# A change to a kernel

A Trainium2 kernel in Tile for eight cores. Each change is traced through the code before it is run; then its result is given, and at the end why.

## The reference

~~~python
import math
import jax, jax.numpy as jnp
from jax import lax
import numpy as np
D_MODEL = 1024
BATCH = 1
SEQ = 256
DEPTH = 2
CONV_WIDTH = D_MODEL // 2
CONV_HEAD_DIM = 64
N_CONV_HEADS = CONV_WIDTH // CONV_HEAD_DIM
CONV_K = 3
SSM_WIDTH = D_MODEL - CONV_WIDTH
SSM_GROUP = 16
SSM_GROUPS = SSM_WIDTH // SSM_GROUP
SSM_STATE = 64
MIX_WIDTH = CONV_WIDTH + SSM_WIDTH
IN_COLS = 3 * CONV_WIDTH + SSM_WIDTH
D_FF = ((8 * D_MODEL // 3 + 127) // 128) * 128
PLE_DIM = 256
EPS = 1e-6
DT_MIN = 1e-3
DT_MAX = 1e-1
kernel_name = "hymba_style_conv_s5_macaron_trunk"
def rmsnorm(x, g):
    xf = x.astype(jnp.float32)
    xf = xf * lax.rsqrt(jnp.mean(xf * xf, axis=-1, keepdims=True) + EPS)
    return (xf * g.astype(jnp.float32)).astype(x.dtype)
def swiglu(u, w_gate, w_up, w_down):
    return (jax.nn.silu(u @ w_gate) * (u @ w_up)) @ w_down
def short_conv_group(z_b, z_c, z_v, conv_w, conv_b):
    v = z_c * z_v
    rhs = conv_w.astype(v.dtype)[:, None, :]
    y = lax.conv_general_dilated(
        v, rhs, window_strides=(1,), padding=[(CONV_K - 1, 0)],
        dimension_numbers=("NWC", "WIO", "NWC"), feature_group_count=CONV_WIDTH)
    return z_b * (y + conv_b.astype(v.dtype))
def s5_group(u_s, A_re, A_im, B_re, B_im, C_re, C_im, D, log_dt, glu_w, glu_b):
    f32 = jnp.float32
    bsz, L, _ = u_s.shape
    u = u_s.astype(f32).reshape(bsz, L, SSM_GROUPS, SSM_GROUP)
    ar, ai = A_re.astype(f32), A_im.astype(f32)
    dt = jnp.exp(log_dt.astype(f32))[:, None]
    mag = jnp.exp(ar * dt)
    ph = ai * dt
    lb_re, lb_im = mag * jnp.cos(ph), mag * jnp.sin(ph)
    nr, ni = lb_re - 1.0, lb_im
    den = ar * ar + ai * ai
    f_re = (nr * ar + ni * ai) / den
    f_im = (ni * ar - nr * ai) / den
    br, bi = B_re.astype(f32), B_im.astype(f32)
    bb_re = f_re[..., None] * br - f_im[..., None] * bi
    bb_im = f_re[..., None] * bi + f_im[..., None] * br
    bu_re = jnp.einsum("blgh,gph->blgp", u, bb_re)
    bu_im = jnp.einsum("blgh,gph->blgp", u, bb_im)
    a_re = jnp.broadcast_to(lb_re[None, None], (1, L, SSM_GROUPS, SSM_STATE))
    a_im = jnp.broadcast_to(lb_im[None, None], (1, L, SSM_GROUPS, SSM_STATE))
    def combine(e1, e2):
        a1r, a1i, b1r, b1i = e1
        a2r, a2i, b2r, b2i = e2
        return (a1r * a2r - a1i * a2i,
                a1r * a2i + a1i * a2r,
                a2r * b1r - a2i * b1i + b2r,
                a2r * b1i + a2i * b1r + b2i)
    _, _, h_re, h_im = lax.associative_scan(combine, (a_re, a_im, bu_re, bu_im), axis=1)
    y = (jnp.einsum("blgp,ghp->blgh", h_re, C_re.astype(f32))
         - jnp.einsum("blgp,ghp->blgh", h_im, C_im.astype(f32))
         + D.astype(f32) * u)
    y = y.reshape(bsz, L, SSM_WIDTH)
    zg = jax.nn.gelu(y)
    out = zg * jax.nn.sigmoid(zg @ glu_w.astype(f32) + glu_b.astype(f32))
    return out.astype(u_s.dtype)
def setup_float32(seed: int = 0) -> dict:
    key = jax.random.key(0)
    ks = iter(jax.random.split(key, 40))
    nrm = lambda shape, s: jax.random.normal(next(ks), shape, jnp.float32) * s
    gain = lambda shape: 1.0 + nrm(shape, 0.02)
    n = jnp.arange(SSM_STATE, dtype=jnp.float32)
    log_dt = jax.random.uniform(next(ks), (DEPTH, SSM_GROUPS), jnp.float32,
                                math.log(DT_MIN), math.log(DT_MAX))
    return {
        "x": nrm((BATCH, SEQ, D_MODEL), 1.0),
        "p": nrm((DEPTH, BATCH, SEQ, PLE_DIM), 1.0),
        "ffn1_norm": gain((DEPTH, D_MODEL)),
        "ffn1_w_gate": nrm((DEPTH, D_MODEL, D_FF), D_MODEL ** -0.5),
        "ffn1_w_up": nrm((DEPTH, D_MODEL, D_FF), D_MODEL ** -0.5),
        "ffn1_w_down": nrm((DEPTH, D_FF, D_MODEL), D_FF ** -0.5),
        "mix_norm": gain((DEPTH, D_MODEL)),
        "w_in": nrm((DEPTH, D_MODEL, IN_COLS), D_MODEL ** -0.5),
        "conv_w": nrm((DEPTH, CONV_K, CONV_WIDTH), CONV_K ** -0.5),
        "conv_b": nrm((DEPTH, CONV_WIDTH), 0.02),
        "ssm_A_re": -0.5 + nrm((DEPTH, SSM_GROUPS, SSM_STATE), 0.01),
        "ssm_A_im": math.pi * n + nrm((DEPTH, SSM_GROUPS, SSM_STATE), 0.01),
        "ssm_B_re": nrm((DEPTH, SSM_GROUPS, SSM_STATE, SSM_GROUP), (2 * SSM_GROUP) ** -0.5),
        "ssm_B_im": nrm((DEPTH, SSM_GROUPS, SSM_STATE, SSM_GROUP), (2 * SSM_GROUP) ** -0.5),
        "ssm_C_re": nrm((DEPTH, SSM_GROUPS, SSM_GROUP, SSM_STATE), (2 * SSM_STATE) ** -0.5),
        "ssm_C_im": nrm((DEPTH, SSM_GROUPS, SSM_GROUP, SSM_STATE), (2 * SSM_STATE) ** -0.5),
        "ssm_D": nrm((DEPTH, SSM_GROUPS, SSM_GROUP), 1.0),
        "ssm_log_dt": log_dt,
        "glu_w": nrm((DEPTH, SSM_WIDTH, SSM_WIDTH), SSM_WIDTH ** -0.5),
        "glu_b": nrm((DEPTH, SSM_WIDTH), 0.02),
        "conv_out_norm": gain((DEPTH, CONV_WIDTH)),
        "ssm_out_norm": gain((DEPTH, SSM_WIDTH)),
        "w_out": nrm((DEPTH, MIX_WIDTH, D_MODEL), MIX_WIDTH ** -0.5),
        "ffn2_norm": gain((DEPTH, D_MODEL)),
        "ffn2_w_gate": nrm((DEPTH, D_MODEL, D_FF), D_MODEL ** -0.5),
        "ffn2_w_up": nrm((DEPTH, D_MODEL, D_FF), D_MODEL ** -0.5),
        "ffn2_w_down": nrm((DEPTH, D_FF, D_MODEL), D_FF ** -0.5),
        "ple_norm": gain((DEPTH, D_MODEL)),
        "ple_w_gate": nrm((DEPTH, D_MODEL, D_MODEL), D_MODEL ** -0.5),
        "ple_w_proj": nrm((DEPTH, PLE_DIM, D_MODEL), PLE_DIM ** -0.5),
        "final_norm": gain((D_MODEL,)),
    }
def reference_float32(x, p, ffn1_norm, ffn1_w_gate, ffn1_w_up, ffn1_w_down, mix_norm, w_in,
              conv_w, conv_b, ssm_A_re, ssm_A_im, ssm_B_re, ssm_B_im, ssm_C_re, ssm_C_im,
              ssm_D, ssm_log_dt, glu_w, glu_b, conv_out_norm, ssm_out_norm, w_out,
              ffn2_norm, ffn2_w_gate, ffn2_w_up, ffn2_w_down, ple_norm, ple_w_gate,
              ple_w_proj, final_norm):
    h = x
    for i in range(DEPTH):
        h = h + 0.5 * swiglu(rmsnorm(h, ffn1_norm[i]), ffn1_w_gate[i], ffn1_w_up[i], ffn1_w_down[i])
        z = rmsnorm(h, mix_norm[i]) @ w_in[i]
        z_b = z[..., :CONV_WIDTH]
        z_c = z[..., CONV_WIDTH:2 * CONV_WIDTH]
        z_v = z[..., 2 * CONV_WIDTH:3 * CONV_WIDTH]
        z_s = z[..., 3 * CONV_WIDTH:]
        y_a = short_conv_group(z_b, z_c, z_v, conv_w[i], conv_b[i])
        y_s = s5_group(z_s, ssm_A_re[i], ssm_A_im[i], ssm_B_re[i], ssm_B_im[i],
                       ssm_C_re[i], ssm_C_im[i], ssm_D[i], ssm_log_dt[i], glu_w[i], glu_b[i])
        y = jnp.concatenate([rmsnorm(y_a, conv_out_norm[i]), rmsnorm(y_s, ssm_out_norm[i])], axis=-1)
        h = h + y @ w_out[i]
        h = h + 0.5 * swiglu(rmsnorm(h, ffn2_norm[i]), ffn2_w_gate[i], ffn2_w_up[i], ffn2_w_down[i])
        gate = jax.nn.sigmoid(rmsnorm(h, ple_norm[i]) @ ple_w_gate[i])
        h = h + (p[i] @ ple_w_proj[i]) * gate
    return rmsnorm(h, final_norm)
_drawn_inputs = setup_float32
def setup_float32(seed=0):
    import zlib
    import numpy as np
    out = dict(_drawn_inputs(seed))
    spreads = {}
    factors = {'ffn1_norm': 4.585,
     'conv_b': 4.423,
     'ssm_A_re': 200.0,
     'glu_b': 8.0,
     'conv_out_norm': 19.386,
     'ssm_out_norm': 18.548,
     'ffn2_norm': 7.444,
     'ple_norm': 200.0,
     'final_norm': 21.328,
     'ssm_A_im': 29.952,
     'ssm_B_re': 40.648,
     'ssm_B_im': 41.416,
     'ssm_C_re': 40.936,
     'ssm_C_im': 41.152,
     'ssm_log_dt': 33.232}
    for name, (base, spread) in spreads.items():
        noise = np.random.default_rng([zlib.crc32(name.encode()), seed]).standard_normal(out[name].shape)
        drawn = base * np.exp(spread * noise) if base else spread * noise
        out[name] = __import__('jax').numpy.asarray(drawn.astype(out[name].dtype))
    for name, factor in factors.items():
        out[name] = (out[name] * factor).astype(out[name].dtype)
    return out
def setup_inputs():
    return {k: jnp.asarray(v).astype(jnp.bfloat16) for k, v in setup_float32(0).items()}
def reference(**inputs):
    out = reference_float32(**{k: v.astype(jnp.float32) for k, v in inputs.items()})
    return jax.tree.map(lambda v: v.astype(jnp.bfloat16), out)
~~~

## The kernel

This version passes the check below. Parts that the changes do not touch are left out, as marked.

~~~python
import math
from concourse import mybir
import concourse.bass as bass
BF = mybir.dt.bfloat16
F32 = mybir.dt.float32
I32 = mybir.dt.int32
ALU = mybir.AluOpType
ACTF = mybir.ActivationFunctionType
GROUPS = [list(range(8))]
NG = 2
T = 256
TG = T // NG
L = TG // 8
NC = TG // 4
EPS = 1e-6
RT = 3.8930613786490805e37
RC = -0.3125 * math.sqrt(RT)
RK = RC * math.sqrt(1024.0)
RM = RC * math.sqrt(512.0)
CORES = ("core_a", "core_b", "hbm")
def input_shard_spec():
    col = (None, None, CORES)
    return {
        "ffn1_w_gate": col, "ffn1_w_up": col, "ffn1_w_down": (None, CORES, None),
        "ffn2_w_gate": col, "ffn2_w_up": col, "ffn2_w_down": (None, CORES, None),
        "ssm_A_re": (None, CORES, None), "ssm_A_im": (None, CORES, None),
        "ssm_B_re": (None, CORES, None, None), "ssm_B_im": (None, CORES, None, None),
        "ssm_C_re": (None, CORES, None, None), "ssm_C_im": (None, CORES, None, None),
        "ssm_D": (None, CORES, None), "ssm_log_dt": (None, CORES),
        "conv_w": (None, None, CORES), "conv_b": (None, CORES),
    }
def bc(ap, axis, n):
    a = ap.unsqueeze(axis)
    shape = list(a.shape)
    shape[axis] = n
    return a.to_broadcast(shape)
class View:
    def __init__(self, root, shape, ops, dtype):
        self.root, self.shape, self.ops, self.dtype = root, tuple(shape), ops, dtype
    def _with(self, shape, op, dtype=None):
        return View(self.root, shape, self.ops + (op,), dtype or self.dtype)
    def __getitem__(self, ix):
        ix = ix if isinstance(ix, tuple) else (ix,)
        shape = []
        for n, j in enumerate(self.shape):
            if n >= len(ix):
                shape.append(j)
            elif isinstance(ix[n], slice):
                shape.append(len(range(*ix[n].indices(j))))
        return self._with(shape, lambda a: a[ix])
    def rearrange(self, pat, **sizes):
        left, right = [[t for t in x.replace("(", " ( ").replace(")", " ) ").split()] for x in pat.split("->")]
        def groups(toks):
            res, cur = [], None
            for t in toks:
                if t == "(":
                    cur = []
                elif t == ")":
                    res.append(cur)
                    cur = None
                elif cur is not None:
                    cur.append(t)
                else:
                    res.append([t])
            return res
        sz = dict(sizes)
        for names, n in zip(groups(left), self.shape):
            known = 1
            for x in names:
                known *= sz.get(x, 1)
            for x in names:
                if x not in sz:
                    sz[x] = n // known
        shape = []
        for names in groups(right):
            n = 1
            for x in names:
                n *= sz[x]
            shape.append(n)
        return self._with(shape, lambda a: a.rearrange(pat, **sizes))
    def unsqueeze(self, axis):
        shape = list(self.shape)
        shape.insert(axis, 1)
        return self._with(shape, lambda a: a.unsqueeze(axis))
    def to_broadcast(self, shape):
        return self._with(shape, lambda a: a.to_broadcast(shape))
    def bitcast(self, dt):
        return self._with(self.shape, lambda a: a.bitcast(dt), dt)
    def get(self):
        a = self.root.get()
        for op in self.ops:
            a = op(a)
        return a
class Root:
    def __init__(self, make, name, tag, bufs):
        self.make, self.name, self.tag, self.bufs, self.tile = make, name, tag, bufs, None
    def get(self):
        if self.tile is None:
            self.tile = self.make()
        return self.tile
class Pool:
    def __init__(self, pool, name, bufs):
        self.pool, self.name, self.bufs, self.count = pool, name, bufs, 0
    def tile(self, shape, dt, name, tag=None):
        self.count += 1
        kw = {"tag": tag} if tag else {}
        root = Root(lambda: self.pool.tile(shape, dt, name=name, **kw), "%s.%s.%d" % (self.name, name, self.count),
                    self.name + "." + (tag or name), self.bufs)
        return View(root, shape, (), dt)
class Fixed:
    def __init__(self, tile, name):
        self.t, self.name, self.tag, self.bufs = tile, name, "fixed." + name, 1
    def get(self):
        return self.t
def real(x):
    return x.get() if isinstance(x, View) else x
class Planner:
    class Eng:
        def __init__(self, plan, name, real):
            self.plan, self.name, self.real = plan, name, real
        def __getattr__(self, op):
            real = getattr(self.real, op)
            def call(*a, **k):
                self.plan.add(self.name, op, real, a, k)
            return call
    def __init__(self):
        self.tasks = []
        self.writers, self.readers, self.avail = {}, {}, {}
        self.last_pe = None
        self.filler, self.fill_time, self.pe_end = None, 0.115, 14.0
    @staticmethod
    def free(ap):
        n = 1
        for d in list(ap.shape)[1:]:
            n *= d
        return n
    def brk(self):
        self.last_pe = None
    def new_task(self, eng):
        t = dict(i=len(self.tasks), eng=eng, dur=0.0, lat=0.13, fns=[], deps=set(), tiles={}, at=0.0)
        self.tasks.append(t)
        return t
    def touch(self, t, outs_, ins_):
        for ap in ins_:
            n = ap.root.name
            t["tiles"][n] = ap.root
            t["deps"].update(self.writers.get(n, ()))
            t["at"] = max(t["at"], self.avail.get(n, 0.0))
            self.readers.setdefault(n, set()).add(t["i"])
        for ap in outs_:
            n = ap.root.name
            t["tiles"][n] = ap.root
            t["deps"].update(self.readers.get(n, ()))
            if t["eng"] == "PE":
                t["deps"].update(self.writers.get(n, ()))
            self.writers.setdefault(n, set()).add(t["i"])
        t["deps"].discard(t["i"])
    def add(self, eng, op, fn, a, k):
        aps = [x for x in list(a) + list(k.values()) if isinstance(x, View)]
        out = k["out"] if "out" in k else a[0]
        ins_ = [x for x in aps if x is not out]
        if eng == "PE":
            key = out.root.name
            if self.last_pe is None or self.last_pe[0] != key:
                self.last_pe = (key, self.new_task("PE"))
            t = self.last_pe[1]
            n = self.free(a[2] if op == "matmul" else out)
            t["dur"] += max(0.028, n / 2200.0)
            t["lat"] = 0.2
        else:
            t = self.new_task(eng)
            n = max(self.free(x) for x in [out] + ins_[:1])
            if eng == "V":
                half = op == "tensor_tensor" and all(x.dtype == BF for x in [out] + ins_)
                t["dur"] = 0.07 + n / (1920.0 if half else 960.0)
            else:
                t["dur"] = 0.095 + n / 1300.0
        self.touch(t, [out], ins_)
        t["fns"].append(lambda: fn(*[real(x) for x in a], **{q: real(x) for q, x in k.items()}))
    def special(self, eng, dur, lat, outs_, ins_, fn):
        t = self.new_task(eng)
        t["dur"], t["lat"] = dur, lat
        self.touch(t, outs_, ins_)
        t["fns"].append(fn)
    def run(self, t0):
# ... lines 186 to 195 left out
            for n in t["tiles"]:
# ... lines 197 to 202 left out
        while cand:
# ... lines 204 to 208 left out
                for n, tl in t["tiles"].items():
# ... lines 210 to 226 left out
            for n, tl in t["tiles"].items():
# ... lines 228 to 231 left out
            if t["eng"] == "PE" and self.filler:
                for _ in range(int((st - self.pe_end) * 0.7 / self.fill_time)):
                    self.filler()
                self.pe_end = end
            for f in t["fns"]:
                f()
            for n, tl in t["tiles"].items():
                left[n] -= 1
                if left[n] == 0:
# ... lines 241 to 247 left out
def kernel(tc, ins, outs):
    nc = tc.nc
    out = outs[0]
    V, S, P, PE, SP = nc.vector, nc.scalar, nc.gpsimd, nc.tensor, nc.sync
    pid = SP.partition_id()
    from contextlib import ExitStack
    with ExitStack() as es:
        cst = es.enter_context(tc.sbuf_pool(name="cst", bufs=1))
        wff = es.enter_context(tc.sbuf_pool(name="wff", bufs=2))
        wmx = es.enter_context(tc.sbuf_pool(name="wmx", bufs=2))
        act = es.enter_context(tc.sbuf_pool(name="act", bufs=2))
        prep = es.enter_context(tc.sbuf_pool(name="prep", bufs=1))
        mm = es.enter_context(tc.psum_pool(name="mm", bufs=3))
        sm = es.enter_context(tc.psum_pool(name="sm", bufs=1))
        rp = Pool(es.enter_context(tc.psum_pool(name="rp", bufs=2)), "rp", 2)
        smr = sm
        sm = Pool(sm, "sm", 1)
        mm = Pool(mm, "mm", 3)
        AVAIL = {}
        xrow = cst.tile([32, 1024], BF, name="xrow")
        for g in range(NG):
            SP.dma_start(out=xrow[g * L:(g + 1) * L, :], in_=ins["x"][0, bass.ds(pid * L + g * TG, L), :])
        g1row = cst.tile([8, 128], BF, name="g1row")
        SP.dma_start(out=g1row[:], in_=ins["ffn1_norm"][0, :].rearrange("(k p) -> k p", p=128))
        ident = cst.tile([128, 128], BF, name="ident")
# ... lines 273 to 275 left out
        ones = cst.tile([128, 128], BF, name="ones")
        V.memset(ones[:], 1.0)
        rowsA = prep.tile([32, 128], BF, name="rowsA")
        V.memset(rowsA[:], 0.0)
        vt = {}
        clk = [13.2]
        def arrives(t, nbytes):
            clk[0] += nbytes / 330e3
            AVAIL[id(t)] = clk[0] + 1.7
        SSM = {}
        def load_ssm(E, l):
            rowsS = prep.tile([4, 128], BF, name="rowsS%d" % l)
            Bt = prep.tile([128, 2, 2, 16], BF, name="Bt%d" % l)
            Cn = prep.tile([64, 2, 64], BF, name="Cn%d" % l)
            E.dma_start(out=rowsS[0:2, :], in_=ins["ssm_A_re"][l].rearrange("(s g) p -> s (g p)", g=2))
            E.dma_start(out=rowsS[2:4, :], in_=ins["ssm_A_im"][l].rearrange("(s g) p -> s (g p)", g=2))
            for i, nm in enumerate(("ssm_B_re", "ssm_B_im")):
                E.dma_start(out=Bt[:, i], in_=ins[nm][l].rearrange("(s g) p h -> (g p) s h", g=2))
            for i, nm in enumerate(("ssm_C_re", "ssm_C_im")):
                E.dma_start(out=Cn[:, i], in_=ins[nm][l].rearrange("g h p -> (g h) p"))
            if l == 0:
                AVAIL.update({id(rowsS): 13.2, id(Bt): 14.2, id(Cn): 15.2})
            else:
                arrives(Bt, 500000)
                AVAIL.update({id(x): clk[0] + 2 for x in (rowsS, Bt, Cn)})
            SSM[l] = (rowsS, Bt, Cn)
        ldt = prep.tile([4, 2], BF, name="ldt")
        ldtb = prep.tile([4, 2, 64], BF, name="ldtb")
        P.dma_start(out=ldt[:], in_=ins["ssm_log_dt"][:, :].rearrange("l (s g) -> (l s) g", g=2))
        load_ssm(P, 0)
        AVAIL[id(ldt)] = 12.9
# ... lines 307 to 312 left out
        def load_ffn(l, nm):
            wg = wff.tile([128, 8, 352], BF, name="wg")
            wu = wff.tile([128, 8, 352], BF, name="wu")
            wd = wff.tile([128, 3, 1024], BF, name="wd")
            sg = ins[nm + "_w_gate"][l].rearrange("(k p) f -> p k f", p=128)
            su = ins[nm + "_w_up"][l].rearrange("(k p) f -> p k f", p=128)
            sd = ins[nm + "_w_down"][l]
            for w, src in ((wg, sg), (wu, su)):
                for k in range(0, 8, 4):
                    for pa, pb in ((0, 43), (43, 86), (86, 128)):
                        SP.dma_start(out=w[pa:pb, k:k + 4, :], in_=src[pa:pb, k:k + 4, :])
            for c in range(0, 1024, 512):
                for k in range(2):
                    SP.dma_start(out=wd[:, k, c:c + 512], in_=sd[k * 128:(k + 1) * 128, c:c + 512])
                SP.dma_start(out=wd[0:96, 2, c:c + 512], in_=sd[256:352, c:c + 512])
            arrives(wg, 1024 * 352 * 2)
            arrives(wu, 1024 * 352 * 2)
            arrives(wd, 1024 * 352 * 2)
            Wd[(l, nm)] = (wg, wu, wd)
        load_ffn(0, "ffn1")
        rowsB = prep.tile([128, 128], BF, name="rowsB")
        V.memset(rowsB[:], 0.0)
        RB = {}
        r = 0
        for nm in ("ffn1_norm", "ffn2_norm", "ple_norm"):
            SP.dma_start(out=rowsB[r:r + 16, :], in_=ins[nm][:, :].rearrange("l (k p) -> (l k) p", p=128))
            RB[nm] = r
            r += 16
        SP.dma_start(out=rowsB[r:r + 8, :], in_=ins["final_norm"][:].rearrange("(k p) -> k p", p=128))
        RB["final"] = r
        r += 8
        SP.dma_start(out=rowsB[r:r + 16, 0:64], in_=ins["conv_out_norm"][:, :].rearrange("l (k p) -> (l k) p", p=64))
        SP.dma_start(out=rowsB[r:r + 16, 64:128], in_=ins["ssm_out_norm"][:, :].rearrange("l (k p) -> (l k) p", p=64))
        RB["mixn"] = r
        r += 16
        AVAIL[id(rowsB)] = clk[0] + 4
        def load_mix(l):
            win = wmx.tile([128, 8, 4, 64], BF, name="win")
            for dj, sj in enumerate((3, 1, 0, 2)):
                for k in (0, 4):
                    SP.dma_start(out=win[:, k:k + 4, dj, :],
                                 in_=ins["w_in"][l, k * 128:k * 128 + 512, bass.ds(pid * 64 + sj * 512, 64)].rearrange(
                                     "(k p) c -> p k c", p=128))
            glu = wmx.tile([128, 8, 512], BF, name="glu")
            gsrc = ins["glu_w"][l].rearrange("(r p) n -> p r n", p=64)
            for rr in range(0, 8, 2):
                SP.dma_start(out=glu[64:128, rr:rr + 2, :], in_=gsrc[:, rr:rr + 2, :])
            gb = wmx.tile([128, 512], BF, name="gb")
            V.memset(gb[64:128], 0.0)
            SP.dma_start(out=gb[64:65, :], in_=ins["glu_b"][l:l + 1, :])
            wo = wmx.tile([128, 8, 1024], BF, name="wo", tag="big")
            for rr in range(8):
                for b in range(2):
                    SP.dma_start(out=wo[b * 64:(b + 1) * 64, rr, :],
                                 in_=ins["w_out"][l, b * 512 + rr * 64:b * 512 + rr * 64 + 64, :])
            arrives(win, 2 * 1024 * 256 * 2)
            arrives(glu, 512 * 512 * 2)
            arrives(wo, 1024 * 1024 * 2)
            Wd[(l, "mix")] = (win, glu, gb, wo)
        def load_ple(l):
            wpg = wmx.tile([128, 8, 1024], BF, name="wpg", tag="big")
# ... lines 374 to 377 left out
            wpp = wmx.tile([128, 2, 1024], BF, name="wpp")
# ... lines 379 to 385 left out
        prow = prep.tile([64, 256], BF, name="prow")
        for g in range(NG):
            SP.dma_start(out=prow[g * 2 * L:(g + 1) * 2 * L, :], in_=ins["p"][:, 0, bass.ds(pid * L + g * TG, L), :])
        AVAIL[id(prow)] = clk[0] + 5
        load_mix(0)
        load_ffn(0, "ffn2")
        load_ssm(SP, 1)
        load_ple(0)
        load_ffn(1, "ffn1")
# ... lines 395 to 397 left out
        ones2 = cst.tile([128, 128], BF, name="ones2")
# ... lines 399 to 401 left out
        e0 = cst.tile([128, 32], BF, name="e0")
        V.memset(e0[64:128], 0.0)
        V.memset(e0[64:65, :], 2.0)
        halfpi = cst.tile([128, 1], F32, name="halfpi")
        V.memset(halfpi[:], math.pi / 2)
        epsr = cst.tile([128, 32], BF, name="epsr")
        epsm = cst.tile([128, 32], BF, name="epsm")
# ... lines 409 to 415 left out
        CE = [cst.tile([128, 2, 5, 2, 64], BF, name="CE%d" % l) for l in range(2)]
        BE = [prep.tile([128, 2, 4, 2, 64], BF, name="BE%d" % l) for l in range(2)]
        WB = [[cst.tile([64, 4, 2, 128], BF, name="WB%d%d" % (l, q_)) for q_ in range(2)] for l in range(2)]
        KW = [cst.tile([64, 4, 64], BF, name="KW%d" % l) for l in range(2)]
        CW = [cst.tile([128, 3, 64], BF, name="CW%d" % l) for l in range(2)]
        V.memset(CE[0][:], 0.0)
        V.memset(BE[0][:], 0.0)
        nidx = cst.tile([128, 8], F32, name="nidx")
# ... lines 424 to 426 left out
        for g in range(NG):
            for l in range(2):
                v = cst.tile([128, TG + 2], BF, name="v%d_%d" % (g, l))
                V.memset(v[64:128, 0:2], 0.0)
                vt[(l, g)] = v
        dumm = cst.tile([1, 1], F32, name="dumm")
        V.memset(dumm[:], 0.0)
        dumo = cst.tile([1, 1], F32, name="dumo")
        zeros = cst.tile([128, 256], BF, name="zeros")
        V.memset(zeros[:], 0.0)
        W0 = cst.tile([128, 1], F32, name="W0")
        V.memset(W0[:], 0.0)
        ci = prep.tile([128, 65], F32, name="ci")
        P.iota(ci[:], [[1, 65]], base=0, channel_multiplier=0, allow_small_or_imprecise_dtypes=True)
        plan = Planner()
        V, S, PE = (plan.Eng(plan, n, e) for n, e in (("V", V), ("S", S), ("PE", PE)))
        names = {}
        def wrap(t, shape, dt):
            names[id(t)] = len(names)
            v = View(Fixed(t, "fix%d" % len(names)), shape, (), dt)
            if id(t) in AVAIL:
                plan.avail[v.root.name] = AVAIL[id(t)]
            return v
        def wrapa(t):
            return wrap(t, [int(x) for x in t.shape], t.dtype)
        ident, ones, ones2, e0, halfpi, epsr, epsm, zeros, nidx, W0, dumm, dumo, xrow, g1row, rowsA, rowsB, prow, ldt, ldtb = [
            wrapa(t) for t in (ident, ones, ones2, e0, halfpi, epsr, epsm, zeros, nidx, W0, dumm, dumo, xrow, g1row, rowsA, rowsB, prow, ldt, ldtb)]
        CE, BE, KW, CW = [[wrapa(t) for t in x] for x in (CE, BE, KW, CW)]
        WB = [[wrapa(t) for t in x] for x in WB]
        Wd = {q: tuple(wrapa(t) for t in x) for q, x in Wd.items()}
        SSM = {q: tuple(wrapa(t) for t in x) for q, x in SSM.items()}
# ... lines 458 to 460 left out
        bank = smr.tile([128, 512], F32, name="bank")
        SS = [View(Fixed(bank[:, g * L:(g + 1) * L], "ss%d" % g), (128, L), (), F32) for g in range(NG)]
        h = []
        pt = sm.tile([128, 8, 32], BF, name="tp", tag="yc")
        for k in range(8):
            PE.transpose(pt[:, k, :], xrow[:, k * 128:(k + 1) * 128], ident[0:32, 0:32])
        tg1 = sm.tile([128, 8], BF, name="tg1", tag="yp")
        PE.transpose(tg1[:], g1row[:], ident[0:8, 0:8])
        for g in range(NG):
            hg = cst.tile([128, 8, L], F32, name="h%d" % g)
            V.tensor_copy(hg[:], pt[:, :, g * L:(g + 1) * L])
            h.append(hg)
        g1 = cst.tile([128, 8], F32, name="g1")
        V.tensor_copy(g1[:], tg1[:])
        def xchg(dst, src, stream, lat, **kw):
            def issue():
                with tc.collective(replica_groups=GROUPS, shared_outs=[real(dst)], sems=1, stream=stream) as cc:
                    n = cc.remote_dma_broadcast_einops(real(dst), real(src), remote_sem=cc.sems[0], **kw)
                    cc.wait_inc(cc.sems[0], n, acquire=[real(dst)])
            plan.special("P", 0.1, lat, [dst], [src], issue)
        def rsqrt(ss, shape):
            y = act.tile(shape, F32, name="ny")
            V.tensor_scalar(y[:].bitcast(I32), ss.bitcast(I32), 1, 0x3FFFFFFF, ALU.logical_shift_right, ALU.bitwise_xor)
            t = act.tile(shape, F32, name="nx")
            V.scalar_tensor_tensor(t[:], y[:], RT, ss, ALU.mult, ALU.mult)
            V.tensor_tensor(t[:], t[:], y[:], ALU.mult)
            a = act.tile(shape, F32, name="na")
            V.scalar_tensor_tensor(a[:], t[:], -4.2, t[:], ALU.add, ALU.mult)
            V.scalar_tensor_tensor(a[:], a[:], 7.0, t[:], ALU.add, ALU.mult)
            r = act.tile(shape, F32, name="nr")
            V.scalar_tensor_tensor(r[:], a[:], -7.0, y[:], ALU.add, ALU.mult)
            return r
        def rstd_of(g, sq, lhs, eps):
            ss = SS[g]
            plan.brk()
            PE.matmul(ss[:], lhs[:], eps[:, 0:L], start=True, stop=False)
            for k in range(8):
                PE.matmul(ss[:], lhs[:], sq[:, k, :], start=False, stop=(k == 7))
            return rsqrt(ss[:], [128, L])
        def gained(g, gn):
            xg = act.tile([128, 8, L], BF, name="xg%d" % g)
            V.tensor_tensor(xg[:], h[g][:], bc(gn, 2, L), ALU.mult)
            return xg
        def squares(g, eng=None):
            sq = act.tile([128, 8, L], BF, name="sq")
            if eng is None:
                S.activation(sq[:], h[g][:], ACTF.Square)
            else:
                eng.tensor_tensor(sq[:], h[g][:], h[g][:], ALU.mult)
            return sq
        GT = {}
        def gather_x(g, gn, eng=None):
            xg = gained(g, gn)
            X = act.tile([128, 8, 8, L], BF, name="X%d" % g)
            xchg(X[:], xg[:], "g%d" % g, 1.6, repeat="R p k i -> S p R k i")
            GT[g] = [X, None, squares(g, eng)]
        def gather_ss(g):
            GT[g][2] = rstd_of(g, GT[g][2], ones, epsr)
        def gather_rs(g):
            RS = act.tile([128, 8, L], F32, name="RS%d" % g)
            xchg(RS[:], GT[g][2][:], "r%d" % g, 1.5, repeat="R p i -> S p R i")
            GT[g][1] = RS
        def ffn(l, nm, g, first=False):
            wg, wu, wd = Wd[(l, nm)]
            X = GT[g][0]
            hid, gus = [], []
            def gate_up(m):
                mp = 128 if m < 2 else 96
                gu = mm.tile([128, 2, TG], F32, name="mm")
                for i, w in enumerate((wg, wu)):
                    for k in range(8):
                        PE.matmul(gu[0:mp, i, :], w[:, k, m * 128:m * 128 + mp], X[:, :, k, :],
                                  start=(k == 0), stop=(k == 7))
                gus.append(gu)
            def evac(m):
                mp = 128 if m < 2 else 96
                RSf = bc(GT[g][1][:].rearrange("p r i -> p (r i)"), 1, 2)
                gs = act.tile([128, 2, TG], BF, name="gs")
                V.scalar_tensor_tensor(gs[0:mp], gus[m][0:mp], RK, RSf[0:mp], ALU.mult, ALU.mult)
                sl = act.tile([128, TG], BF, name="sl")
                S.activation(sl[0:mp], gs[0:mp, 0], ACTF.Silu)
                hd = act.tile([128, TG], BF, name="hd%d_%d" % (g, m))
                V.tensor_tensor(hd[0:mp], gs[0:mp, 1], sl[0:mp], ALU.mult)
                hid.append(hd)
                return sl
            for m in range(3):
                gate_up(m)
                evac(m)
            part = cst.tile([128, 8, 8, L], BF, name="part%d" % g, tag="part%d" % g)
            MB = 256 // TG
            for m2 in range(8 // MB):
                dn = mm.tile([128, MB, TG], F32, name="mm")
                for i in range(MB):
                    m = m2 * MB + i
                    for k in range(3):
                        kp = 128 if k < 2 else 96
                        PE.matmul(dn[:, i, :], wd[0:kp, k, m * 128:(m + 1) * 128], hid[k][0:kp, :],
                                  start=(k == 0), stop=(k == 2))
                dst = part[:, :, MB * m2:MB * m2 + MB, :].rearrange("p s m i -> p m s i")
                srcv = dn[:].rearrange("p m (s i) -> p m s i", s=8)
                if m2 % 2 == 0:
                    V.tensor_copy(dst, srcv)
                else:
                    S.activation(dst, srcv, ACTF.Copy)
            rv = cst.tile([128, 8, 8, L], BF, name="rv%d" % g, tag="rv%d" % g)
            xchg(rv[:], part[:], "g%d" % g, 1.6, rearrange="R p S k i -> S p R k i")
            GT[g] = [rv]
        def ffn_reduce(g):
            rv = GT[g][0]
            rd = rp.tile([128, 8, L], F32, name="rd", tag="rd")
            for r_ in range(8):
                PE.matmul(rd[:].rearrange("p k i -> p (k i)"), ident[:], rv[:, r_].rearrange("p k i -> p (k i)"),
                          start=(r_ == 0), stop=(r_ == 7))
            V.scalar_tensor_tensor(h[g][:], rd[:], 0.5, h[g][:], ALU.mult, ALU.add)
# ... lines 575 to 579 left out
        parA = cst.tile([128, 32], F32, name="parA")
        parB = cst.tile([128, 128], F32, name="parB")
        def gain(nm, l=0):
            if nm == "mix_norm":
                return parA[:, 8 * l:8 * l + 8]
            return parB[:, RB[nm] + 8 * l:RB[nm] + 8 * l + 8]
        MAGIC = 12582912.0
        C1, C2 = 6.28125, 2 * math.pi - 6.28125
        ROT = {}
        def cmul(E, outr, outi, xr, xi, yr, yi, ta, tb):
            E.tensor_tensor(ta, xr, yr, ALU.mult)
            E.tensor_tensor(tb, xi, yi, ALU.mult)
            E.tensor_tensor(outr, ta, tb, ALU.subtract)
            E.tensor_tensor(ta, xr, yi, ALU.mult)
            E.tensor_tensor(tb, xi, yr, ALU.mult)
            E.tensor_tensor(outi, ta, tb, ALU.add)
        def prep_layer(l):
            rowsS, Bt, Cn = SSM[l]
            def pt_(shape, nm, dt=F32):
                return prep.tile(shape, dt, name="%s_%d" % (nm, l))
            tps = sm.tile([128, 8], BF, name="tps", tag="yp")
            PE.transpose(tps[:, 0:4], rowsS[0:4, :], ident[0:4, 0:4])
            parS = pt_([128, 4], "parS")
            V.tensor_copy(parS[:], tps[:, 0:4])
            ar, ai = parS[:, 0:2], parS[:, 2:4]
            a1 = pt_([128, 2], "a1")
# ... lines 606 to 608 left out
            def reduce_angle(x, shape, nm):
                t = pt_(shape, nm + "t")
                V.tensor_scalar(t[:], x[:], 1.0 / (2 * math.pi), MAGIC, ALU.mult, ALU.add)
                V.tensor_scalar(t[:], t[:], MAGIC, None, ALU.subtract)
                r_ = pt_(shape, nm + "r")
                V.scalar_tensor_tensor(r_[:], t[:], -C1, x[:], ALU.mult, ALU.add)
                V.scalar_tensor_tensor(r_[:], t[:], -C2, r_[:], ALU.mult, ALU.add)
                V.tensor_scalar(r_[:], r_[:], 3.1415925, -3.1415925, ALU.min, ALU.max)
                return r_
            def sincos(r_, shape, nm):
                sn = pt_(shape, nm + "s")
                S.activation(sn[:], r_[:], ACTF.Sin)
                ab = pt_(shape, nm + "a")
                V.scalar_tensor_tensor(ab[:], r_[:], -1.0, r_[:], ALU.mult, ALU.max)
                cs = pt_(shape, nm + "c")
                S.activation(cs[:], ab[:], ACTF.Sin, scale=-1.0, bias=halfpi[:, 0:1])
                return sn, cs
# ... lines 626 to 672 left out
            BL = pt_([128, 2, 4, 2, 16], "BL")
            CL = pt_([128, 2, 5, 2, 16], "CL")
# ... lines 675 to 686 left out
            for s in range(2):
                tb_ = sm.tile([64, 4, 2, 128], BF, name="tp", tag="yc")
# ... lines 689 to 691 left out
                if s == 0:
                    V.tensor_copy(WB[l][s][:], tb_[:])
                else:
                    S.activation(WB[l][s][:], tb_[:], ACTF.Copy)
            if l == 0:
                tpa = sm.tile([128, 32], BF, name="tpa", tag="yp")
                PE.transpose(tpa[:], rowsA[:], ident[0:32, 0:32])
                V.tensor_copy(parA[:], tpa[:])
            for t in range(3):
                c = 16 + l * 3 + t
                V.tensor_scalar(CW[l][64:128, t, :], ident[64:128, 64:128], parA[64:128, c:c + 1], None, ALU.mult)
            ang = pt_([128, 2, 65], "ang")
            V.tensor_tensor(ang[:], bc(phn[:, 3], 2, 65), bc(ci[:], 1, 2), ALU.mult)
            angr = reduce_angle(ang, [128, 2, 65], "an")
            ROT[l] = sincos(angr, [128, 2, 65], "rot")
            rt = cst.tile([128, 2, 2, NC + 1], F32, name="rt%d" % l)
# ... lines 708 to 711 left out
            tpc = sm.tile([128, 64], BF, name="tpc", tag="yp")
            PE.transpose(tpc[:], Cn[:].rearrange("p i c -> p (i c)"), ident[0:64, 0:64])
            tpcv = tpc[:].rearrange("p (a g h) -> p a g h", a=2, g=2)
            for gh in range(2):
                for i in range(2):
# ... lines 717 to 725 left out
            kp = rp.tile([64, 4, 64], F32, name="rd", tag="rd")
# ... lines 727 to 732 left out
            V.scalar_tensor_tensor(KW[l][:, 0, :], ident[0:64, 0:64], parA[0:64, 24 + l:25 + l],
                                   kp[:, 0, :], ALU.mult, ALU.add)
            V.tensor_copy(KW[l][:, 1:4, :], kp[:, 1:4, :])
        V.tensor_copy(ldtb[:], bc(ldt[:], 2, 64))
        tpd = sm.tile([128, 8], BF, name="tps", tag="yp")
        PE.transpose(tpd[:, 0:4], ldtb[:].rearrange("a g p -> a (g p)"), ident[0:4, 0:4])
        dtt = prep.tile([128, 4], F32, name="dtt")
        S.activation(dtt[:], tpd[:, 0:4], ACTF.Exp)
        S.activation(dumo[:], dtt[0:1, 0:1], ACTF.Silu)
        prep_layer(0)
        pT = cst.tile([128, 2, NG, 2, L], BF, name="pT")
        def late_params():
            tpb = sm.tile([128, 128], BF, name="tpb", tag="yp")
            PE.transpose(tpb[:], rowsB[:], ident[:])
            V.tensor_copy(parB[:], tpb[:])
            tpp = sm.tile([128, 2, 64], BF, name="tp", tag="yc")
            for k in range(2):
                PE.transpose(tpp[:, k, :], prow[:, k * 128:(k + 1) * 128], ident[0:64, 0:64])
            V.tensor_copy(pT[:].rearrange("p k g l t -> p k (g l t)"), tpp[:])
        ylast = {}
        def mix(l, g):
            X, RS, _ = GT[g]
            win, glu, gb, wo = Wd[(l, "mix")]
            z = mm.tile([128, 2, TG], F32, name="mm")
# ... lines 757 to 760 left out
            u = act.tile([128, TG], BF, name="u")
            zv = act.tile([128, TG], BF, name="zv")
# ... lines 763 to 765 left out
            Sp = rp.tile([128, 2, 2, NC], F32, name="rd", tag="rd")
# ... lines 767 to 773 left out
            p1 = act.tile([128, 2, 2, NC], F32, name="p1")
            p2 = act.tile([128, 2, 2, NC], F32, name="p2")
            V.tensor_tensor(p1[:], Sp[:], bc(ctab[:, :, c0 + 1:c0 + NC + 1], 1, 2), ALU.mult)
            V.tensor_tensor(p2[:], Sp[:], bc(stab[:, :, c0 + 1:c0 + NC + 1], 1, 2), ALU.mult)
            W = act.tile([128, 2, 2, NC + 1], F32, name="W")
# ... lines 779 to 784 left out
            ys = act.tile([128, 2, 2, NC + 1], F32, name="ys%d" % g)
# ... lines 786 to 789 left out
            q1 = act.tile([128, 2, 2, NC], F32, name="q1")
            q2 = act.tile([128, 2, 2, NC], F32, name="q2")
# ... lines 792 to 794 left out
            Xs = act.tile([128, 2, 2, NC], BF, name="Xs")
# ... lines 796 to 798 left out
            if g > 0:
                S.activation(v[64:128, 0:2], vt[(l, g - 1)][64:128, TG:TG + 2], ACTF.Copy)
            V.tensor_tensor(v[64:128, 2:TG + 2], zv[64:128], u[64:128], ALU.mult)
            yc = sm.tile([128, TG], F32, name="yc")
            for t in range(3):
                PE.matmul(yc[0:64], CW[l][64:128, t, :], v[64:128, t:t + TG], start=(t == 0), stop=(t == 2))
            Y = act.tile([128, 8, L], BF, name="Y")
            Yf = Y[:].rearrange("p s i -> p (s i)")
            V.scalar_tensor_tensor(Yf[0:64], yc[0:64], parA[0:64, 22 + l:23 + l], zv[0:64], ALU.add, ALU.mult)
            yp = sm.tile([128, TG], F32, name="yp")
            ypv = yp[:].rearrange("p (c j) -> p c j", j=4)
            uc = u[:].rearrange("p (c j) -> p c j", j=4)
            for lag in range(4):
# ... lines 812 to 819 left out
            gs2 = act.tile([128, TG], F32, name="gs2")
# ... lines 821 to 824 left out
            Gt = act.tile([128, 8, L], BF, name="Gt%d" % g)
            xchg(Gt[:], Y[:], "g%d" % g, 1.5, rearrange="R p S i -> S p R i")
            q = rp.tile([128, 4, L], F32, name="rd", tag="rd")
# ... lines 828 to 831 left out
            tq = act.tile([128, 4, L], F32, name="tq")
            S.activation(tq[:], q[:], ACTF.Tanh, scale=0.25)
            Z = act.tile([128, 8, L], BF, name="Z")
            sq = act.tile([128, 8, L], BF, name="sq")
# ... lines 836 to 839 left out
            Zg = act.tile([128, 8, L], F32, name="hg")
            V.tensor_tensor(Zg[:], Z[:], bc(gain("mixn", l), 2, L), ALU.mult)
            rs = rstd_of(g, sq, ones2, epsm)
            Zn = act.tile([128, 8, L], BF, name="Zn")
            V.scalar_tensor_tensor(Zn[:], Zg[:], RM, bc(rs[:], 1, 8), ALU.mult, ALU.mult)
            o = rp.tile([128, 8, L], F32, name="rd", tag="rd")
# ... lines 846 to 849 left out
        PJ = {}
        def ple_proj(l, g):
            wpg, wpp = Wd[(l, "ple")]
            pj = sm.tile([128, 8, L], F32, name="yp")
            for m in range(8):
                for k in range(2):
                    PE.matmul(pj[:, m, :], wpp[:, k, m * 128:(m + 1) * 128], pT[:, k, g, l, :],
                              start=(k == 0), stop=(k == 1))
            pjs = act.tile([128, 8, L], F32, name="pjs%d" % g)
            S.activation(pjs[:], pj[:], ACTF.Copy, scale=0.5)
            PJ[g] = pjs
        def ple(l, g):
# ... lines 862 to 864 left out
            o = rp.tile([128, 8, L], F32, name="rd", tag="rd")
# ... lines 866 to 871 left out
            tg = act.tile([128, 8, L], F32, name="tg")
# ... lines 873 to 876 left out
        def final(g):
            xf = gained(g, gain("final"))
            sq = squares(g)
            po = sm.tile([L, 8, 128], BF, name="tp", tag="yc")
# ... lines 881 to 888 left out
            rs2 = act.tile([L, 1], F32, name="rs2")
            V.tensor_scalar(rs2[:], rs[:], RK, None, ALU.mult)
            ot = act.tile([L, 1024], BF, name="ot")
            V.tensor_scalar(ot[:, 0:512], po[:, 0:4].rearrange("p k c -> p (k c)"), rs2[:, 0:1], None, ALU.mult)
            S.activation(ot[:, 512:1024], po[:, 4:8].rearrange("p k c -> p (k c)"), ACTF.Copy, scale=rs2[:, 0:1])
            fin = wmx.tile([L, 8, 1024], BF, name="fin", tag="big")
# ... lines 895 to 926 left out
        plan.filler = lambda: rpe.matmul(bank[:, 256:512], idr, zr, start=True, stop=True)
# ... lines 928 to 930 left out
~~~

## The check

Each version is built for the chip and then run in the instruction-level simulator with its race detector on. The run must end, and the outputs must be finite and agree with the reference within bounds. A version can fail by a data race, a semaphore race, a deadlock, NaN or inf, wrong values, a read of memory that it has not written, or a refusal by the build. The simulator fills memory that was never written with NaN and refuses most reads of bytes that still belong to an earlier tile. Tile gives a tile its slot at its first write; tiles of one tag take their slots in the order in which the code first writes them, while other ready work may be reordered; a deadlock over slots is found when the kernel is built. The race detector takes semaphore waits and drains, with what follows from them, as order. Queue order serves between TensorE's matmuls and transposes, except in the row-tile case below; on another engine it does not order a compute instruction's write after an earlier compute instruction's read, whatever the distance. It also counts as data races, when nothing orders them, two engines on one PSUM bank and 32-partition quadrant, reads included; two matmuls from different row tiles of one tiling mode into one bank and quadrant; and two Pool instructions in which different Q7 cores both read or both write the same 16 partitions, the cores being counted from each operand's start partition. A wait on an engine's compute instruction covers its earlier compute instructions. Most reads of SBUF or PSUM bytes last written under another tensor's name are refused, padding included.

## Change 1, to the kernel above

~~~diff
--- before.py
+++ after.py
@@ -35,10 +35,13 @@
     shape[axis] = n
     return a.to_broadcast(shape)
 class View:
-    def __init__(self, root, shape, ops, dtype):
+    def __init__(self, root, shape, ops, dtype, dep=None):
         self.root, self.shape, self.ops, self.dtype = root, tuple(shape), ops, dtype
+        self.dep = dep or root.name
     def _with(self, shape, op, dtype=None):
-        return View(self.root, shape, self.ops + (op,), dtype or self.dtype)
+        return View(self.root, shape, self.ops + (op,), dtype or self.dtype, self.dep)
+    def part(self, name):
+        return View(self.root, self.shape, self.ops, self.dtype, self.dep + "." + name)
     def __getitem__(self, ix):
         ix = ix if isinstance(ix, tuple) else (ix,)
         shape = []
@@ -142,14 +145,14 @@
         return t
     def touch(self, t, outs_, ins_):
         for ap in ins_:
-            n = ap.root.name
-            t["tiles"][n] = ap.root
+            n = ap.dep
+            t["tiles"][ap.root.name] = ap.root
             t["deps"].update(self.writers.get(n, ()))
             t["at"] = max(t["at"], self.avail.get(n, 0.0))
             self.readers.setdefault(n, set()).add(t["i"])
         for ap in outs_:
-            n = ap.root.name
-            t["tiles"][n] = ap.root
+            n = ap.dep
+            t["tiles"][ap.root.name] = ap.root
             t["deps"].update(self.readers.get(n, ()))
             if t["eng"] == "PE":
                 t["deps"].update(self.writers.get(n, ()))
@@ -160,7 +163,7 @@
         out = k["out"] if "out" in k else a[0]
         ins_ = [x for x in aps if x is not out]
         if eng == "PE":
-            key = out.root.name
+            key = out.dep
             if self.last_pe is None or self.last_pe[0] != key:
                 self.last_pe = (key, self.new_task("PE"))
             t = self.last_pe[1]
@@ -230,7 +233,7 @@
                     pool.remove(min(pool))
                     held.add(n)
             if t["eng"] == "PE" and self.filler:
-                for _ in range(int((st - self.pe_end) * 0.7 / self.fill_time)):
+                for _ in range(int((st - self.pe_end) * (0.3 if st < 20.0 else 0.6) / self.fill_time)):
                     self.filler()
                 self.pe_end = end
             for f in t["fns"]:
@@ -257,12 +260,12 @@
         wmx = es.enter_context(tc.sbuf_pool(name="wmx", bufs=2))
         act = es.enter_context(tc.sbuf_pool(name="act", bufs=2))
         prep = es.enter_context(tc.sbuf_pool(name="prep", bufs=1))
-        mm = es.enter_context(tc.psum_pool(name="mm", bufs=3))
+        mm = es.enter_context(tc.psum_pool(name="mm", bufs=4))
         sm = es.enter_context(tc.psum_pool(name="sm", bufs=1))
         rp = Pool(es.enter_context(tc.psum_pool(name="rp", bufs=2)), "rp", 2)
         smr = sm
         sm = Pool(sm, "sm", 1)
-        mm = Pool(mm, "mm", 3)
+        mm = Pool(mm, "mm", 4)
         AVAIL = {}
         xrow = cst.tile([32, 1024], BF, name="xrow")
         for g in range(NG):
@@ -280,8 +283,8 @@
         vt = {}
         clk = [13.2]
         def arrives(t, nbytes):
-            clk[0] += nbytes / 330e3
-            AVAIL[id(t)] = clk[0] + 1.7
+            clk[0] += nbytes / 315e3
+            AVAIL[id(t)] = clk[0] + 2.0
         SSM = {}
         def load_ssm(E, l):
             rowsS = prep.tile([4, 128], BF, name="rowsS%d" % l)
@@ -330,6 +333,7 @@
             arrives(wd, 1024 * 352 * 2)
             Wd[(l, nm)] = (wg, wu, wd)
         load_ffn(0, "ffn1")
+        clk[0] += 1.5
         rowsB = prep.tile([128, 128], BF, name="rowsB")
         V.memset(rowsB[:], 0.0)
         RB = {}
@@ -345,7 +349,8 @@
         SP.dma_start(out=rowsB[r:r + 16, 64:128], in_=ins["ssm_out_norm"][:, :].rearrange("l (k p) -> (l k) p", p=64))
         RB["mixn"] = r
         r += 16
-        AVAIL[id(rowsB)] = clk[0] + 4
+        clk[0] += 1.2
+        AVAIL[id(rowsB)] = clk[0] + 2.5
         def load_mix(l):
             win = wmx.tile([128, 8, 4, 64], BF, name="win")
             for dj, sj in enumerate((3, 1, 0, 2)):
@@ -361,10 +366,11 @@
             V.memset(gb[64:128], 0.0)
             SP.dma_start(out=gb[64:65, :], in_=ins["glu_b"][l:l + 1, :])
             wo = wmx.tile([128, 8, 1024], BF, name="wo", tag="big")
-            for rr in range(8):
+            for rr in range(0, 8, 2):
                 for b in range(2):
-                    SP.dma_start(out=wo[b * 64:(b + 1) * 64, rr, :],
-                                 in_=ins["w_out"][l, b * 512 + rr * 64:b * 512 + rr * 64 + 64, :])
+                    osrc = ins["w_out"][l, b * 512 + rr * 64:b * 512 + rr * 64 + 128, :].rearrange("(r p) n -> p r n", p=64)
+                    for c in range(0, 1024, 512):
+                        SP.dma_start(out=wo[b * 64:(b + 1) * 64, rr:rr + 2, c:c + 512], in_=osrc[:, :, c:c + 512])
             arrives(win, 2 * 1024 * 256 * 2)
             arrives(glu, 512 * 512 * 2)
             arrives(wo, 1024 * 1024 * 2)
@@ -386,7 +392,8 @@
         prow = prep.tile([64, 256], BF, name="prow")
         for g in range(NG):
             SP.dma_start(out=prow[g * 2 * L:(g + 1) * 2 * L, :], in_=ins["p"][:, 0, bass.ds(pid * L + g * TG, L), :])
-        AVAIL[id(prow)] = clk[0] + 5
+        clk[0] += 1.0
+        AVAIL[id(prow)] = clk[0] + 3
         load_mix(0)
         load_ffn(0, "ffn2")
         load_ssm(SP, 1)
@@ -464,7 +471,7 @@
         pt = sm.tile([128, 8, 32], BF, name="tp", tag="yc")
         for k in range(8):
             PE.transpose(pt[:, k, :], xrow[:, k * 128:(k + 1) * 128], ident[0:32, 0:32])
-        tg1 = sm.tile([128, 8], BF, name="tg1", tag="yp")
+        tg1 = rp.tile([128, 8], BF, name="tg1", tag="rd")
         PE.transpose(tg1[:], g1row[:], ident[0:8, 0:8])
         for g in range(NG):
             hg = cst.tile([128, 8, L], F32, name="h%d" % g)
@@ -547,17 +554,16 @@
                 gate_up(m)
                 evac(m)
             part = cst.tile([128, 8, 8, L], BF, name="part%d" % g, tag="part%d" % g)
-            MB = 256 // TG
-            for m2 in range(8 // MB):
-                dn = mm.tile([128, MB, TG], F32, name="mm")
-                for i in range(MB):
-                    m = m2 * MB + i
-                    for k in range(3):
-                        kp = 128 if k < 2 else 96
-                        PE.matmul(dn[:, i, :], wd[0:kp, k, m * 128:(m + 1) * 128], hid[k][0:kp, :],
-                                  start=(k == 0), stop=(k == 2))
-                dst = part[:, :, MB * m2:MB * m2 + MB, :].rearrange("p s m i -> p m s i")
-                srcv = dn[:].rearrange("p m (s i) -> p m s i", s=8)
+            dn = [mm.tile([128, 4, TG], F32, name="mm") for _ in range(2)]
+            for k in range(3):
+                kp = 128 if k < 2 else 96
+                for m in range(8):
+                    PE.matmul(dn[m // 4][:, m % 4, :], wd[0:kp, k, m * 128:(m + 1) * 128], hid[k][0:kp, :],
+                              start=(k == 0), stop=(k == 2), skip_group_check=True)
+                plan.brk()
+            for m2 in range(4):
+                dst = part[:, :, 2 * m2:2 * m2 + 2, :].rearrange("p s m i -> p m s i")
+                srcv = dn[m2 // 2][:, 2 * (m2 % 2):2 * (m2 % 2) + 2].rearrange("p m (s i) -> p m s i", s=8)
                 if m2 % 2 == 0:
                     V.tensor_copy(dst, srcv)
                 else:
@@ -597,7 +603,7 @@
             rowsS, Bt, Cn = SSM[l]
             def pt_(shape, nm, dt=F32):
                 return prep.tile(shape, dt, name="%s_%d" % (nm, l))
-            tps = sm.tile([128, 8], BF, name="tps", tag="yp")
+            tps = rp.tile([128, 8], BF, name="tps", tag="rd")
             PE.transpose(tps[:, 0:4], rowsS[0:4, :], ident[0:4, 0:4])
             parS = pt_([128, 4], "parS")
             V.tensor_copy(parS[:], tps[:, 0:4])
@@ -694,7 +700,7 @@
                 else:
                     S.activation(WB[l][s][:], tb_[:], ACTF.Copy)
             if l == 0:
-                tpa = sm.tile([128, 32], BF, name="tpa", tag="yp")
+                tpa = rp.tile([128, 32], BF, name="tpa", tag="rd")
                 PE.transpose(tpa[:], rowsA[:], ident[0:32, 0:32])
                 V.tensor_copy(parA[:], tpa[:])
             for t in range(3):
@@ -709,7 +715,7 @@
             for s in range(2):
                 S.activation(rt[:, :, s, 1:], mag[:, 3, s:s + 1].unsqueeze(1).to_broadcast([128, 2, NC]), ACTF.Copy)
             ROT[("rho", l)] = rt
-            tpc = sm.tile([128, 64], BF, name="tpc", tag="yp")
+            tpc = rp.tile([128, 64], BF, name="tpc", tag="rd")
             PE.transpose(tpc[:], Cn[:].rearrange("p i c -> p (i c)"), ident[0:64, 0:64])
             tpcv = tpc[:].rearrange("p (a g h) -> p a g h", a=2, g=2)
             for gh in range(2):
@@ -734,7 +740,7 @@
                                    kp[:, 0, :], ALU.mult, ALU.add)
             V.tensor_copy(KW[l][:, 1:4, :], kp[:, 1:4, :])
         V.tensor_copy(ldtb[:], bc(ldt[:], 2, 64))
-        tpd = sm.tile([128, 8], BF, name="tps", tag="yp")
+        tpd = rp.tile([128, 8], BF, name="tps", tag="rd")
         PE.transpose(tpd[:, 0:4], ldtb[:].rearrange("a g p -> a (g p)"), ident[0:4, 0:4])
         dtt = prep.tile([128, 4], F32, name="dtt")
         S.activation(dtt[:], tpd[:, 0:4], ACTF.Exp)
@@ -742,7 +748,7 @@
         prep_layer(0)
         pT = cst.tile([128, 2, NG, 2, L], BF, name="pT")
         def late_params():
-            tpb = sm.tile([128, 128], BF, name="tpb", tag="yp")
+            tpb = rp.tile([128, 128], BF, name="tpb", tag="rd")
             PE.transpose(tpb[:], rowsB[:], ident[:])
             V.tensor_copy(parB[:], tpb[:])
             tpp = sm.tile([128, 2, 64], BF, name="tp", tag="yc")
@@ -799,13 +805,13 @@
             if g > 0:
                 S.activation(v[64:128, 0:2], vt[(l, g - 1)][64:128, TG:TG + 2], ACTF.Copy)
             V.tensor_tensor(v[64:128, 2:TG + 2], zv[64:128], u[64:128], ALU.mult)
-            yc = sm.tile([128, TG], F32, name="yc")
+            yy = sm.tile([128, TG], F32, name="yy", tag="yc")
+            yc, yp = yy.part("c"), yy.part("p")
             for t in range(3):
                 PE.matmul(yc[0:64], CW[l][64:128, t, :], v[64:128, t:t + TG], start=(t == 0), stop=(t == 2))
             Y = act.tile([128, 8, L], BF, name="Y")
             Yf = Y[:].rearrange("p s i -> p (s i)")
             V.scalar_tensor_tensor(Yf[0:64], yc[0:64], parA[0:64, 22 + l:23 + l], zv[0:64], ALU.add, ALU.mult)
-            yp = sm.tile([128, TG], F32, name="yp")
             ypv = yp[:].rearrange("p (c j) -> p c j", j=4)
             uc = u[:].rearrange("p (c j) -> p c j", j=4)
             for lag in range(4):
@@ -850,7 +856,7 @@
         PJ = {}
         def ple_proj(l, g):
             wpg, wpp = Wd[(l, "ple")]
-            pj = sm.tile([128, 8, L], F32, name="yp")
+            pj = rp.tile([128, 8, L], F32, name="pj", tag="rd")
             for m in range(8):
                 for k in range(2):
                     PE.matmul(pj[:, m, :], wpp[:, k, m * 128:(m + 1) * 128], pT[:, k, g, l, :],
~~~

### Trace

1. Hunks in order.
   - `View` gains `dep` and `part`; `touch` and `add` key dependencies and PE tasks by `ap.dep`, tiles by `root.name`.
   - The filler factor changes from 0.7 to 0.3 or 0.6.
   - Pool `mm` goes from 3 to 4 bufs.
   - `arrives` and several `clk` or `AVAIL` estimates change.
   - The `wo` load takes two `rr` and half the columns per DMA.
   - `tg1`, `tps`, `tpa`, `tpc`, `tpd`, `tpb` move from `sm` tag `yp` to `rp` tag `rd`.
   - `ffn`: the down projection becomes k-outer over two `dn` tiles of `[128, 4, TG]`.
   - `mix`: `yc` and `yp` become two parts of one tile `yy`, tag `yc`.
   - `ple_proj`: `pj` moves to `rp` tag `rd`.

2. Do the banks still fit? Before: `mm` 3, `sm` tags `yc`, `yp`, `bank` 3, `rp` 2, which is 8. After: 4 + 2 + 2 = 8, since every printed `yp` tag is gone. The largest tile of `mm` is now 4 x 128 x 4 = 2048 bytes, exactly one bank. `pj` is 8 x 16 x 4 = 512 bytes. Closed by `bufs=4` beside the removal of `tag="yp"`.

3. Does the `dep` rewrite lose an ordering? Without `part`, `self.dep = dep or root.name` gives the old key, and `_with` carries it on. `wrap` stores `plan.avail[v.root.name]`, which is read under `n = ap.dep`; for fixed tiles the two are equal. Slots are still counted through `t["tiles"][ap.root.name]`. The body of `run` is partly left out. The planner only chooses the emission order; the tile framework adds the semaphores on the real access. Nothing fails in the printed lines.

4. Does the `wo` load put the same rows in place? For rr = 0, b = 0 the source is rows 0..127, viewed `(r p) n -> p r n` with p = 64: r = 0 is rows 0..63 and r = 1 is rows 64..127. The destination is `wo[0:64, 0:2, c:c+512]`. For rr = 2, b = 1 the source starts at 512 + 128 = 640, matching the old rr = 2 start, and r = 1 starts at 704, the old rr = 3. The last trip, rr = 6, b = 1, covers 896..1023. Columns 0..511 and 512..1023 are both loaded. Dim 0 alone steps partitions on the SBUF side. Every byte is written as before.

5. Do the moved transposes stay legal? Each writes a BF tile from a BF input by PE and is evacuated by V or S. `pj` is F32, written by matmul and read by `S.activation`. Every tile is one bank of `rp`, with two slots. In the printed lines each is written and then read by a copy, without holding another `rd` tile open for it. Slot choice is in `run`, partly left out. Shown lines give no cycle.

6. Do the two halves of `yy` harm each other? `yc[0:64]` takes three matmuls into quadrants 0 and 1. The lines that write and read `yp` are left out in `mix`; `Y`'s upper half and `glu[64:128]` are consistent with rows 64:128 for it, but that is not printed. If so, the Trainium skill's PSUM page says groups in different quadrants of one bank are independent, so neither start flag clears the other's bits. Closed only as far as the printed lines go. Since both share one real tile, the framework tracks bank overlap between PE and V.

7. The down projection, traced. TG = 256/2 = 128, so `dn[0]` is one bank holding m = 0..3 at columns 0..127, 128..255, 256..383 and 384..511; `dn[1]` holds m = 4..7. The lines are `for k in range(3)`, inside it `for m in range(8)`, with `start=(k == 0), stop=(k == 2), skip_group_check=True`. Each output is 128 partitions, so all four quadrants are touched. Question: do four groups open at once in one bank keep their sums? The PSUM page of the Trainium skill states that a starting matmul clears the written bits over the whole 2 KiB bank in the quadrants it writes, leaving the data, and that a matmul without the flag overwrites where the bit is clear.

8. First trip, k = 0. m = 0 clears the bank and sets bits of columns 0..127. m = 1 starts too: it clears all 512 columns, then sets 128..255. m = 2 clears again and sets 256..383. m = 3 clears again and sets 384..511. After k = 0 all four data blocks are present, but only m = 3 has its bits set. `dn[1]` goes the same way: only m = 7 keeps its bits.

9. Middle trip, k = 1. m = 0 has start False and finds clear bits, so it overwrites the k = 0 product with the k = 1 product and sets the bits. m = 1 and m = 2 do likewise. m = 3 finds set bits and adds. Last trip, k = 2 with 96 rows: every block has set bits and adds. The result is k1 + k2 for m = 0, 1, 2, 4, 5, 6, and k0 + k1 + k2 only for m = 3 and 7.

10. Does planner order rescue this? PE tasks on one key depend on earlier writers through `t["deps"].update(self.writers.get(n, ()))`, so each `dn` tile's three tasks stay in k order. Within a task the four m run in text order. The filler writes `bank[:, 256:512]`, another bank, so it neither causes nor repairs the loss. The old code finished each m over all k before the next m started, so no group was cut; the new order removes that. `skip_group_check=True` suggests that a check on open groups is bypassed, and the hardware raises no error for this.

11. Is the loss large enough? For six of eight output blocks, 128 of each core's 352 hidden rows are dropped, about 36 percent of the terms, on every core and in every printed use of `ffn`. The partials go through `xchg(rv[:], part[:] ...)` into `ffn_reduce`, which adds half of them to `h`. With `ffn1_norm` scaled by 4.585 and `ffn2_norm` by 7.444 the branch is not small beside `h`. The values stay finite, since data and stale bits are all from real products.

12. Remaining places. `srcv = dn[m2 // 2][:, 2 * (m2 % 2):2 * (m2 % 2) + 2]` gives m pairs 0-1, 2-3, 4-5, 6-7 for m2 = 0..3, and `dst` takes the same pairs: indices correct. Two readers on V and S share one `dn` bank, but it is one tensor, whose same-bank accesses the framework serialises. Two `dn` tiles out of four `mm` slots leave two for `gu`.

13. Weighing. The unseen `yp` rows and slot choices are only possibilities. The repeated start in one bank is certain on every schedule and leaves finite, incomplete sums. The forecast is that the run ends and the comparison with the reference fails.

Verdict before the run: it gives wrong values (chance of passing: 4 in 100).

### Result

The version gave wrong values.

~~~text
AssertionError: relative error 9.958234e-01 > 2e-2
assert 0.9958233886730192 < 0.02
~~~

## Trying a fix

Steps 7 to 9 found it: `start=(k == 0)` for four `m` in one `dn` bank loses the k = 0 product of six blocks, hence relative error 9.958234e-01 against 2e-2. Each bank needs one clearing start, at its first matmul.

~~~diff
--- before.py
+++ after.py
@@ -560,5 +560,5 @@
                 for m in range(8):
                     PE.matmul(dn[m // 4][:, m % 4, :], wd[0:kp, k, m * 128:(m + 1) * 128], hid[k][0:kp, :],
-                              start=(k == 0), stop=(k == 2), skip_group_check=True)
+                              start=(k == 0 and m % 4 == 0), stop=(k == 2), skip_group_check=True)
                 plan.brk()
             for m2 in range(4):
~~~

At k = 0, m = 0 and m = 4 clear their banks; the other six blocks find clear bits and overwrite, and k = 1 and k = 2 then add everywhere. This needs the starting matmul to stay first in its bank; within a task the four `m` run in text order, and PE writers of one `dn` key depend on earlier ones. No space or count changes. The left-out `yp` lines could still hide a second fault, which weighs little. Chance of passing: 88 in 100.

The patched version passed the check.

The pass confirms that one start per bank, at `m = 0` and `m = 4`, lets all eight blocks keep their three products; the patched version was not run on a chip. It cures the fault and gives up nothing: k-outer order, two `dn` tiles, four `mm` slots and the shared `yy` stay. The printed lines show no second place with groups open together in one bank. The change's other hunks were not tested alone.

## Why change 1 failed

The deciding rule is in the Trainium skill's PSUM page: on trn2 a starting matmul clears the written bits of its whole 2 KiB bank in the quadrants it writes, and a later matmul without the flag overwrites where the bit is clear. A chip would be harmed too: the page measures this loss on trn2, with no error raised. The earlier kernel finished all k of one m before the next m started, which protected it.

The trace in hindsight. The forecast was right. Steps 7 to 9 decided it, and their counts and those of step 11 hold. Step 10 rightly rules out the planner, since PE writers of one `dn` key depend on earlier ones.

One detail of step 5 is false: it says that each moved tile is read by a copy in the printed lines, but `tpd` is read by `S.activation(dtt[:], tpd[:, 0:4], ACTF.Exp)`, and the reads of `tpc` are among the left-out lines of `prep_layer`. The result does not turn on it. Steps 3, 5 and 6 rested partly on left-out lines of `run`, `prep_layer` and `mix`. Step 11 speaks of every printed use of `ffn`, but its calls are left out; only its body is printed. The patched version keeps the shared `yy` tile, the `rd` moves and the four `mm` slots, so in the simulator those doubts gave no failure.

To carry over. When a matmul loop is reordered so that several accumulation groups are open in one PSUM bank and quadrant, count the start flags per bank: on trn2 only the first matmul issued there may carry one, and the groups must use disjoint columns. Zeroing the region from VectorE first, with no start flag on any matmul, also works on trn2.
